# A change to a kernel

A Trainium2 kernel in Tile. Each change is traced through the code before it is run; then its result is given, and at the end why.

## The inputs

From the reference program:

~~~python
D_MODEL = 1024
BATCH = 1
SEQ = 512
DEPTH = 1
DEC_BATCH = 8
DEC_SEQ = 4
PAST_LEN = 4096
PAGE_SIZE = 128
N_ATT_HEADS = 4
QK_DIM = 64
V_DIM = 2 * QK_DIM
ATT_WIDTH = N_ATT_HEADS * V_DIM
GMLP_WIDTH = D_MODEL - ATT_WIDTH
N_GMLP_GROUPS = 4
GMLP_GROUP_CH = GMLP_WIDTH // N_GMLP_GROUPS
GMLP_CHUNK = 128
MIX_WIDTH = ATT_WIDTH + GMLP_WIDTH
Q_COLS = N_ATT_HEADS * 2 * QK_DIM
IN_COLS = 2 * Q_COLS + ATT_WIDTH + 2 * GMLP_WIDTH
D_FF = 4 * D_MODEL
Q_BLOCK = 128
EPS = 1e-6
kernel_name = "hymba_diffattn_chunkgmlp_decode_step"
_first_inputs = setup_inputs
_narrow_inputs = setup_inputs
~~~

The reference program's inputs, by name, type and shape:

~~~text
x_prompt: float32 [1, 512, 1024]
x_sample: float32 [8, 4, 1024]
cache_k: float32 [1, 320, 128, 4, 2, 64]
cache_v: float32 [1, 320, 128, 4, 128]
page_table: int32 [8, 32]
norm_mix: float32 [1, 1024]
w_in: float32 [1, 1024, 2560]
q_gain: float32 [1, 64]
k_gain: float32 [1, 64]
lambda_q1: float32 [1, 64]
lambda_k1: float32 [1, 64]
lambda_q2: float32 [1, 64]
lambda_k2: float32 [1, 64]
subln_gain: float32 [1, 128]
gv_gain: float32 [1, 4, 128]
w_spatial: float32 [1, 4, 128, 128]
b_spatial: float32 [1, 4, 128]
w_out: float32 [1, 1024, 1024]
norm_ffn: float32 [1, 1024]
w_up: float32 [1, 1024, 4096]
w_down: float32 [1, 4096, 1024]
~~~

## The kernel

This version passes the check below. Parts that the changes do not touch are left out, as marked.

~~~python
from contextlib import ExitStack
import concourse.bass as bass
import concourse.tile as tile
from concourse import mybir
from concourse._compat import with_exitstack
from concourse.masks import make_identity
F32 = mybir.dt.float32
F32R = mybir.dt.float32r
I32 = mybir.dt.int32
ACTF = mybir.ActivationFunctionType
ALU = mybir.AluOpType
AX = mybir.AxisListType
# ... lines 13 to 15 left out
T = TP + TS
H = 4
NB = 8
NCH = 64
EPS = 1e-6
SCALE = 0.125
LAM_INIT = 0.2
NEG = -1.0e30
G1 = 4
# ... lines 25 to 30 stand in the diff
    tc: tile.TileContext,
    x_prompt, x_sample, cache_k, cache_v, page_table, norm_mix, w_in,
    q_gain, k_gain, lambda_q1, lambda_k1, lambda_q2, lambda_k2,
    subln_gain, gv_gain, w_spatial, b_spatial, w_out, norm_ffn, w_up, w_down,
    y_prompt, y_sample, k_prompt, v_prompt, k_sample, v_sample, gv_sample,
):
    nc = tc.nc
    V, A, PE, G, SP = nc.vector, nc.scalar, nc.tensor, nc.gpsimd, nc.sync
    xp = x_prompt.rearrange("b (n p) d -> p (b n) d", p=128)
    xs_d = x_sample.rearrange("b t d -> (b t) d")
# ... lines 41 to 48 left out
    kp = k_prompt.rearrange("a b (n p) h c d -> p (a b n) (h c d)", p=128)
    vp = v_prompt.rearrange("a b (n p) h d -> p (a b n) (h d)", p=128)
    kso = k_sample.rearrange("a b t h c d -> (a b t) (h c d)")
    vso = v_sample.rearrange("a b t h d -> (a b t) (h d)")
    gso = gv_sample.rearrange("a b t w -> (a b t) w")
    const = ctx.enter_context(tc.tile_pool(name="const", bufs=1))
# ... lines 55 to 74 stand in the diff
        return ap.unsqueeze(1).to_broadcast([n, k, ap.shape[-1]])
    Thi = big.tile([128, 8, T], F32R, name="Thi")
    Tlo = big.tile([128, 8, T], F32R, name="Tlo")
    R = [big.tile([128, 4 * T], F32, tag=f"r{i}", name=f"r{i}") for i in range(4)]
    qT = R[0][:, 0:2048].rearrange("p (h t) -> p h t", h=4)
    gv = R[1][:, 0:2048].rearrange("p (n c) -> p n c", n=4)
    kT = R[1][:, 0:2048].rearrange("p (h t) -> p h t", h=4)
    vN = R[2][:, 0:2048].rearrange("p (n c) -> p n c", n=4)
    mix = R[3][:, 0:2048].rearrange("p (n c) -> p n c", n=4)
    hN = []
    acc = [R[2 + m // 4][:, (m % 4) * T:(m % 4) * T + T] for m in range(8)]
    ahi = []
    alo = []
    idt = const.tile([128, 128], F32, name="idt")
# ... lines 89 to 92 left out
    strip = const.tile([128, 2, 60], F32, name="strip")
    selb = [const.tile([128, 64], F32, name=f"selb{i}") for i in range(2)]
    mpb = const.tile([128, 4], F32, name="mpb")
    mh = const.tile([128, 4], F32, name="mh")
    maskn = const.tile([64, 32], F32, name="maskn")
    bdm = const.tile([32, 32], F32, name="bdm")
    pf = const.tile([128, 8], F32, name="pf")
    idxK = const.tile([128, NCH], I32, name="idxK")
    idxV = const.tile([128, NCH, 4], I32, name="idxV")
    gcol = const.tile([128, 32], F32, name="gcol")
    bhalf = const.tile([128, 4], F32, name="bhalf")
    wT = const.tile([128, 4, 128], F32, name="wT")
    wTs = const.tile([32, 4, 32], F32, name="wTs")
    bsr = const.tile([32, 20], F32, name="bsr")
    qg = const.tile([128, 64], F32, name="qg")
# ... lines 108 to 117 stand in the diff
    kTs = smp.tile([128, 4, 32], F32, name="kTs")
    mixs = smp.tile([32, 512], F32, name="mixs")
    gvs = smp.tile([32, 512], F32, tag="gvs", name="gvs")
    On = smp.tile([64, 512], F32, name="On")
    oacc = smp.tile([64, 512], F32, name="oacc")
    ml = smp.tile([64, 32], F32, name="ml")
    WL = []
    for c0 in (0, 256, 2048, 2304, 1536, 1792, 512, 768, 1024, 1280):
        for hf in range(2):
            WL.append(wi[:, 4 * hf:4 * hf + 4, c0:c0 + 256])
    def add_wo():
        for c0 in range(0, 1024, 256):
            for hf in range(2):
                WL.append(wo[:, 4 * hf:4 * hf + 4, c0:c0 + 256])
# ... lines 132 to 140 left out
    for g in range(G1):
        if g == G1 - 1:
            seq.append(("wos", 0))
            add_wo()
        seq.append(("prompt", g))
        add_group(g)
    ex = list(range(G1))
    for g in range(G1, NG):
        if ex:
            seq.append(("sample", ex[0]))
            add_group(ex.pop(0))
        seq.append(("joint", g))
        add_group(g)
    raws = {}
    cvt = {}
    st = {"raw": 0, "cv": 0, "use": 0}
# ... lines 157 to 163 stand in the diff
    def w_conv():
        i = st["cv"]
        if i < len(WL):
            raw = raws.pop(i)
            hi = wp.tile([128, 4, 256], F32R, tag="wh", name="wh")
            lo = wp.tile([128, 4, 256], F32R, tag="wl", name="wl")
            A.copy(out=hi, in_=raw)
            V.tensor_tensor(out=lo, in0=raw, in1=hi, op=ALU.subtract)
            cvt[i] = (hi, lo)
            st["cv"] += 1
            w_issue()
    def w_get():
# ... lines 176 to 240 stand in the diff
    def packed(hiw, low, kts, ps, first, last):
        for i, (a, b) in enumerate(kts):
# ... lines 243 to 282 stand in the diff
        make_identity(nc, idt)
        G.iota(F[:, 1].rearrange("p (a b) -> p a b", b=32), pattern=[[1, 4], [0, 32]], **kw)
        G.iota(F[:, 2].rearrange("p (a b) -> p a b", b=8), pattern=[[0, 16], [1, 8]], **kw)
        G.iota(F[:, 3].rearrange("p (a b c) -> p a b c", b=4, c=8), pattern=[[0, 4], [1, 4], [0, 8]], **kw)
        G.iota(F[:, 4].rearrange("p (a b c) -> p a b c", b=8, c=4), pattern=[[0, 4], [1, 8], [0, 4]], **kw)
        G.iota(F[:, 5], pattern=[[1, 128]], **kw)
        G.iota(F[:, 6].rearrange("p (a b) -> p a b", b=4), pattern=[[0, 32], [1, 4]], **kw)
        G.memset(strip, 0.0)
        G.memset(ones, 1.0)
        G.memset(causal, 0.0)
        G.affine_select(out=causal, in_=causal, pattern=[[-1, 128]], compare_op=ALU.is_ge, fill=NEG, base=0,
                        channel_multiplier=1)
        ss = rms_scale([xs], 32)
        V.scalar_tensor_tensor(out=xs, in0=xs, scalar=ss[:32, 0:1], in1=gm[0:32], op0=ALU.mult, op1=ALU.mult)
        ps = dt_()
        for k in range(8):
            PE.transpose(ps[:, 32 * k:32 * k + 32], xs[:, 128 * k:128 * k + 128], idt[:32, :32])
        pack(ps[:, 0:256].rearrange("p (k t) -> p k t", k=8), 8)
        for half in range(2):
            ps = dt_()
            n = 4 if half == 0 else 1
            for i in range(n):
                PE.transpose(ps[:, 128 * i:128 * i + 128], F[:, 4 * half + i], idt)
            V.tensor_copy(out=pf[:, 4 * half:4 * half + n], in_=ps.rearrange("p (f m) -> p f m", f=4)[:, 0:n, 0])
        f32_, fq, f8, fpb, fb4 = (pf[:, i:i + 1] for i in range(5))
        for q in range(4):
            V.tensor_scalar(out=idxK[32 * q:32 * q + 32, :], in0=ptb[32 * q:32 * q + 32, :, q], scalar1=32.0,
                            scalar2=pf[32 * q:32 * q + 32, 0:1], op0=ALU.mult, op1=ALU.add)
        vc = st_()
        V.scalar_tensor_tensor(out=vc[:, 0:1], in0=f32_, scalar=4.0, in1=fq, op0=ALU.mult, op1=ALU.add)
# ... lines 313 to 320 stand in the diff
        V.tensor_scalar(out=mh, in0=F[:, 5, 0:4], scalar1=fq, scalar2=None, op0=ALU.is_equal)
        V.tensor_scalar(out=strip[:, :, 28:32], in0=F[:, 2, 0:8].rearrange("p (c t) -> p c t", c=2), scalar1=f8,
                        scalar2=None, op0=ALU.is_equal)
        V.tensor_scalar(out=Em, in0=F[:, 6, 0:32], scalar1=pf[:, 7:8], scalar2=None, op0=ALU.is_equal)
        V.tensor_scalar(out=bdm, in0=F[0:32, 4, 0:32], scalar1=pf[0:32, 4:5], scalar2=None, op0=ALU.is_equal)
        V.tensor_scalar(out=maskn, in0=F[0:64, 4, 0:32], scalar1=pf[0:64, 4:5], scalar2=None, op0=ALU.is_equal)
        V.scalar_tensor_tensor(out=maskn, in0=F[0:64, 5, 0:32], scalar=pf[0:64, 0:1], in1=maskn, op0=ALU.is_le,
                               op1=ALU.mult)
        V.tensor_scalar(out=maskn, in0=maskn, scalar1=-1.0, scalar2=-NEG, op0=ALU.add, op1=ALU.mult)
        return xt, gm, gsrc, lt, wsn
    def setup2(gsrc, lt, wsn):
        ps = dt_()
        PE.transpose(ps[:, 0:32], gsrc[0:32, 0:128], idt[:32, :32])
        V.tensor_copy(out=gcol, in_=ps[:, 0:32])
        V.tensor_scalar(out=bhalf, in0=gcol[:, 16:20], scalar1=0.5, scalar2=None, op0=ALU.mult)
        V.tensor_scalar(out=sg, in0=sg, scalar1=1.0 - LAM_INIT, scalar2=None, op0=ALU.mult)
        V.tensor_tensor(out=lt[:, 0:128], in0=lt[:, 0:128], in1=lt[:, 128:256], op=ALU.mult)
        e = st_()
        V.tensor_reduce(out=e[:, 0:2], in_=lt[:, 0:128].rearrange("p (a d) -> p a d", a=2), axis=AX.X, op=ALU.add)
        A.activation(out=e[:, 0:2], in_=e[:, 0:2], func=ACTF.Exp)
        V.scalar_tensor_tensor(out=neglam, in0=e[:, 1:2], scalar=-LAM_INIT, in1=e[:, 0:1], op0=ALU.add,
                               op1=ALU.subtract)
        V.memset(lamsgn[0:32], 1.0)
        V.tensor_copy(out=lamsgn[32:64], in_=neglam[32:64])
        ps = dt_()
        for g in range(4):
            PE.transpose(ps[:, 128 * g:128 * g + 128], wsn[:, 128 * g:128 * g + 128], idt)
        A.activation(out=wT.rearrange("p g t -> p (g t)"), in_=ps, func=ACTF.Copy, scale=0.5)
        G.affine_select(out=wT, in_=wT, pattern=[[0, 4], [1, 128]], compare_op=ALU.is_ge, fill=0.0, base=0,
                        channel_multiplier=-1)
        er = st_()
        wsr = zt_()
        V.tensor_copy(out=wsr[:, 0:16].rearrange("p (g t) -> p g t", g=4), in_=wT[:, :, 0:4])
        V.tensor_copy(out=wsr[:, 16:20], in_=bhalf)
        ps = dt_()
        mm(ps[0:32, 0:20], Em, wsr[:, 0:20], True, True)
        V.tensor_copy(out=bsr, in_=ps[0:32, 0:20])
        for g in range(4):
            V.tensor_tensor(out=wTs[:, g].rearrange("p (b t) -> p b t", b=8),
                            in0=bc(bsr[:, 4 * g:4 * g + 4], 32, 8),
                            in1=bdm.rearrange("p (b t) -> p b t", b=8), op=ALU.mult)
# ... lines 362 to 367 left out
    Ob = {}
    aux = {}
    def gK(n):
        if n < NCH:
            t = kvp.tile([128, 2048], F32, tag="kraw", name="kraw", bufs=2)
# ... lines 373 to 381 stand in the diff
                vr[n, q] = t
    def k_tr(n):
        m, jj = divmod(n, 2)
        if jj == 0:
# ... lines 386 to 393 stand in the diff
                    out=t[32 * q:32 * q + 32].rearrange("p (h x e) m -> p h x e m", x=2, e=2)[:, :, c, :, 8 * q + 4 * c:8 * q + 4 * c + 4],
                    in_=qT4.rearrange("p (h x e) m -> p h x e m", x=2, e=2)[:, :, c, :, 4 * b:4 * b + 4])
    def scores(m):
        b, pj = divmod(m, 4)
        if pj == 0:
            qz_fill(b)
        if pj % 2 == 0:
            Sb[b, pj // 2] = psx.tile([128, 512], F32, tag="S", name="S", bufs=2)
        S = Sb[b, pj // 2]
        kt = ktp.pop(m)
# ... lines 404 to 410 stand in the diff
            V.tensor_reduce(out=a[:, k:k + 1], in_=Sb[b, k], axis=AX.X, op=ALU.max)
        V.tensor_tensor(out=a[:, 0:1], in0=a[:, 0:1], in1=a[:, 1:2], op=ALU.max)
        V.tensor_scalar(out=a[:, 4:8], in0=mpb, scalar1=a[:, 0:1], scalar2=None, op0=ALU.mult)
        aux[b] = a
    def sm2(b):
        a = aux.pop(b)
        ps = dt_()
        mm(ps[:, 0:4], Rm, a[:, 4:8], True, True)
        mc = smp.tile([128, 4], F32, tag="mc", name="mc", bufs=2)
        V.tensor_reduce(out=mc[:, 0:1], in_=ps[:, 0:4], axis=AX.X, op=ALU.max)
        V.tensor_scalar(out=mc[:, 1:2], in0=mc[:, 0:1], scalar1=-SCALE, scalar2=None, op0=ALU.mult)
        P = kvp.tile([128, 1024], F32, tag="pp", name="P")
        for k in range(2):
            A.activation(out=P[:, 512 * k:512 * k + 512], in_=Sb.pop((b, k)), func=ACTF.Exp, bias=mc[:, 1:2],
                         scale=SCALE, accum_out=mc[:, 2 + k:3 + k])
        V.tensor_tensor(out=mc[:, 2:3], in0=mc[:, 2:3], in1=mc[:, 3:4], op=ALU.add)
        lm = smp.tile([128, 8], F32, tag="lm", name="lm", bufs=2)
        V.tensor_scalar(out=lm[:, 0:4], in0=mh, scalar1=mc[:, 2:3], scalar2=None, op0=ALU.mult)
        V.tensor_scalar(out=lm[:, 4:8], in0=mh, scalar1=mc[:, 0:1], scalar2=0.25, op0=ALU.mult, op1=ALU.mult)
        Pt[b] = P
        aux[b] = lm
    def ptr(b, k):
        if k == 0:
            PTt[b] = kvp.tile([128, 8, 4, 4, 8], F32, tag="ptt", name="PT")
        ps = dt_()
        for i in range(4):
            n = 4 * k + i
            PE.transpose(ps[:, 128 * i:128 * i + 128], Pt[b][:, 128 * n:128 * n + 128], idt)
        pv = ps.rearrange("p (n h q x) -> p n h q x", n=4, h=4, q=4)
        for i in range(4):
            dst = PTt[b][:, 4 * k + i].rearrange("p q h x -> p h q x")
            if i % 2:
                A.copy(out=dst, in_=pv[:, i])
            else:
                V.tensor_copy(out=dst, in_=pv[:, i])
    def av(n):
        b, j = divmod(n, 8)
        if j == 0:
# ... lines 449 to 454 stand in the diff
                        in0=Ob.pop(b).rearrange("p (h d) -> p h d", h=4),
# ... lines 456 to 462 stand in the diff
        ps = dt_()
        mm(ps[0:64, :], sel, om[:, 0:512], True, True)
        ps2 = dt_()
        mm(ps2[0:64, 0:8], sel, lm, True, True)
        if b == 0:
            V.tensor_copy(out=oacc, in_=ps[0:64, :])
            V.tensor_copy(out=ml[:, 0:8], in_=ps2[0:64, 0:8])
        else:
            V.tensor_tensor(out=oacc, in0=oacc, in1=ps[0:64, :], op=ALU.add)
            V.tensor_tensor(out=ml[:, 0:8], in0=ml[:, 0:8], in1=ps2[0:64, 0:8], op=ALU.add)
    micro = []
    for n in range(NCH + LAG + 1):
        a, c = [], []
        if n >= 2 and n % 2 == 0 and n <= NCH:
            a.append((scores, (n // 2 - 1,)))
# ... lines 478 to 489 stand in the diff
                a.append((fin1, (m // 8,)))
                c.append((fin2, (m // 8,)))
        if n >= 8 and n % 8 == 1 and n < NCH + 8:
            a.append((ptr, ((n - 9) // 8, 0)))
            c.append((ptr, ((n - 9) // 8, 1)))
        if n < NCH:
            c.append((k_tr, (n,)))
        if n >= 8 and n % 8 == 0 and n <= NCH:
            c.append((sm2, (n // 8 - 1,)))
        d = 0.5 if (n < LAG or n >= NCH) else 1.0
        micro.append((d / 2, a))
        micro.append((d / 2, c))
    kv = {"i": 0, "t": 0.0, "on": False, "q": False}
    TAU = [5.0]
    def pump(dt):
        if not kv["on"]:
            return
        kv["t"] += dt
        while kv["i"] < len(micro) and kv["t"] >= micro[kv["i"]][0] * TAU[0]:
            w, fs = micro[kv["i"]]
            if not kv["q"] and any(f is scores for f, _ in fs):
                kv["t"] = w * TAU[0]
                break
            kv["t"] -= w * TAU[0]
# ... lines 514 to 534 stand in the diff
        V.tensor_tensor(out=Tlo[:, k0:k0 + 4, 128 * t:128 * t + 128], in0=psv, in1=hi, op=ALU.subtract)
    def optB(ps, t, hiw, low, half):
        tok = slice(128 * t, 128 * t + 128)
        for b in range(4):
            k = 4 * half + b
            mm(ps, Thi[:, k, tok], hiw[:, b, :], half == 0 and b == 0, False)
            mm(ps, Thi[:, k, tok], low[:, b, :], False, False)
            mm(ps, Tlo[:, k, tok], hiw[:, b, :], False, half == 1 and b == 3)
    def tr_pair(zn, n, dst, scale):
        ps = dt_()
        for j in range(2):
            PE.transpose(ps[:, 128 * j:128 * j + n], zn[:n, 128 * j:128 * j + 128], idt[:n, :n])
        psv = ps[:, 0:256].rearrange("p (j t) -> p j t", j=2)[:, :, 0:n]
        if scale is None:
# ... lines 549 to 654 stand in the diff
        ps = dt_()
        psv = ps[0:64, 0:128].rearrange("p (h s) -> p h s", h=4)
        for c in range(2):
            for h in range(4):
                mm(psv[32 * c:32 * c + 32, h, :], qTs[64 * c:64 * c + 64, h, :], kTs[64 * c:64 * c + 64, h, :], True, True)
        pn = tt_()
        pv = pn[0:64, 0:128].rearrange("p (h s) -> p h s", h=4)
        V.tensor_tensor(out=pv, in0=psv, in1=bc(maskn, 64, 4), op=ALU.add)
        V.tensor_reduce(out=ml[:, 8:12], in_=pv, axis=AX.X, op=ALU.max)
        V.tensor_tensor(out=pv, in0=pv, in1=ml[:, 8:12].unsqueeze(2).to_broadcast([64, 4, 32]), op=ALU.subtract)
        A.activation(out=pn[0:64, 0:128], in_=pn[0:64, 0:128], func=ACTF.Exp, scale=SCALE)
        V.tensor_reduce(out=ml[:, 12:16], in_=pv, axis=AX.X, op=ALU.add)
        yield 1.0
        ps = dt_()
# ... lines 669 to 671 left out
        A.copy(out=pT[0:32], in_=ps[0:32, 0:256])
        yield 0.5
        ps = dt_()
        for h in range(4):
            mm(ps[0:64, 128 * h:128 * h + 128], pT[0:32, 64 * h:64 * h + 64], vs[:, 128 * h:128 * h + 128], True, True)
        A.copy(out=On, in_=ps[0:64, :])
        yield 1.0
    def attn_a(i, h):
        nk = 128 * (i + 1)
        tok = slice(128 * i, 128 * i + 128)
        S = [dt_(), dt_()]
# ... lines 683 to 689 left out
        V.tensor_scalar(out=a[:, 0:2], in0=a[:, 0:2], scalar1=-SCALE, scalar2=None, op0=ALU.mult)
        for c in range(2):
            A.activation(out=P[c][:, 0:nk], in_=S[c][:, 0:nk], func=ACTF.Exp, bias=a[:, c:c + 1], scale=SCALE,
                         accum_out=a[:, 2 + c:3 + c])
        V.reciprocal(out=a[:, 2:4], in_=a[:, 2:4])
        V.tensor_tensor(out=a[:, 3:4], in0=a[:, 3:4], in1=neglam, op=ALU.mult)
        V.tensor_scalar(out=P[0][:, 0:nk], in0=P[0][:, 0:nk], scalar1=a[:, 2:3], scalar2=None, op0=ALU.mult)
        V.scalar_tensor_tensor(out=P[0][:, 0:nk], in0=P[1][:, 0:nk], scalar=a[:, 3:4], in1=P[0][:, 0:nk],
                               op0=ALU.mult, op1=ALU.add)
        aux["a", i, h] = P[0]
    def attn_b(i, h):
        a = aux.pop(("a", i, h))
        ps = dt_()
        for s in range(i + 1):
            PE.transpose(ps[:, 128 * s:128 * s + 128], a[:, 128 * s:128 * s + 128], idt)
        at = tt_()
        A.copy(out=at[:, 0:128 * (i + 1)], in_=ps[:, 0:128 * (i + 1)])
        aux["at", i, h] = at
    def subln(o, n, done):
        cat = tt_()
        cv_ = cat[:n, 0:512]
        A.copy(out=cv_, in_=o)
        sq = tt_()
        sv = sq[:n, 0:512]
# ... lines 714 to 720 stand in the diff
                V.scalar_tensor_tensor(out=cv_[:, hs], in0=cv_[:, hs], scalar=ss[:n, h:h + 1], in1=sg[:n],
                                       op0=ALU.mult, op1=ALU.mult)
            done(cat)
        later(go)
    def attn_c(i, h):
        at = aux.pop(("at", i, h))
        if h == 0:
            aux["oa"] = psx.tile([128, 512], F32, tag="oa", name="oa")
        o = aux["oa"]
        for s in range(i + 1):
            mm(o[:, 128 * h:128 * h + 128], at[:, 128 * s:128 * s + 128], vN[:, s, 128 * h:128 * h + 128], s == 0, s == i)
        if h == 3:
            def go(cat):
                for k0, src in ((0, cat[:, 0:512]), (4, mix[:, i, :])):
                    ps = dt_()
                    for k in range(4):
                        PE.transpose(ps[:, 128 * k:128 * k + 128], src[:, 128 * k:128 * k + 128], idt)
                    split(ps.rearrange("p (k t) -> p k t", k=4), k0, i)
# ... lines 739 to 755 left out
        for _ in range(3):
            flush()
    def out_proj():
# ... lines 759 to 761 left out
        for p in range(4):
            A_, B_ = w_get(), w_get()
# ... lines 764 to 776 left out
        ss = rms_scale(hN, 128)
# ... lines 778 to 782 left out
        V.tensor_copy(out=rb[:, 0:512], in_=psr)
# ... lines 784 to 796 left out
        A.copy(out=acc[m][:, tok], in_=ps[:, 0:n])
        tmp = tt_()
        V.scalar_tensor_tensor(out=tmp[:, 0:n], in0=ps[:, 0:n], scalar=gcol[:, 8 + m:9 + m], in1=rb[:, 0:n],
                               op0=ALU.mult, op1=ALU.mult)
        A.copy(out=Thi[:, m, tok], in_=tmp[:, 0:n])
        V.tensor_tensor(out=Tlo[:, m, tok], in0=tmp[:, 0:n], in1=Thi[:, m, tok], op=ALU.subtract)
# ... lines 803 to 850 left out
    def finish(dp):
# ... lines 852 to 861 left out
        ps = dt_()
# ... lines 863 to 865 left out
        cols = slice(256 * dp, 256 * dp + 256)
        V.tensor_tensor(out=z[0:32], in0=ps[0:32, 0:256], in1=aux["ysum"][:, cols], op=ALU.add)
        SP.dma_start(out=ys[:, cols], in_=z[0:32])
    def ffn_sample(g, first):
# ... lines 870 to 874 left out
        for pr in range(2):
# ... lines 876 to 880 left out
            zs = combine(ps)
            V.tensor_scalar(out=zs[0:32], in0=zs[0:32], scalar1=0.0, scalar2=None, op0=ALU.max)
            V.tensor_tensor(out=zs[0:32], in0=zs[0:32], in1=zs[0:32], op=ALU.mult)
            def go(pr=pr, zs=zs):
                ps = dt_()
                for j in range(2):
                    PE.transpose(ps[:, 32 * j:32 * j + 32], zs[0:32, 128 * j:128 * j + 128], idt[:32, :32])
                psv = ps[:, 0:64].rearrange("p (j t) -> p j t", j=2)
                A.copy(out=apk[:, 2 * pr:2 * pr + 2, 0:32], in_=psv)
                V.tensor_tensor(out=apk[:, 2 * pr:2 * pr + 2, 32:64], in0=psv, in1=apk[:, 2 * pr:2 * pr + 2, 0:32],
                                op=ALU.subtract)
            yield 1.7
            go()
        for dp in range(4):
# ... lines 895 to 900 left out
            cols = slice(256 * dp, 256 * dp + 256)
# ... lines 902 to 909 left out
    def sample_merge():
# ... lines 911 to 913 left out
        V.tensor_tensor(out=mx, in0=ml[:, 4:8], in1=ml[:, 8:12], op=ALU.max)
        V.tensor_tensor(out=w[:, 4:8], in0=ml[:, 4:8], in1=mx, op=ALU.subtract)
        V.tensor_tensor(out=w[:, 8:12], in0=ml[:, 8:12], in1=mx, op=ALU.subtract)
        A.activation(out=w[:, 4:12], in_=w[:, 4:12], func=ACTF.Exp, scale=SCALE)
        V.tensor_tensor(out=w[:, 12:16], in0=w[:, 4:8], in1=ml[:, 0:4], op=ALU.mult)
        V.tensor_tensor(out=w[:, 16:20], in0=w[:, 8:12], in1=ml[:, 12:16], op=ALU.mult)
        V.tensor_tensor(out=w[:, 12:16], in0=w[:, 12:16], in1=w[:, 16:20], op=ALU.add)
        V.reciprocal(out=w[:, 12:16], in_=w[:, 12:16])
        V.tensor_scalar(out=w[:, 12:16], in0=w[:, 12:16], scalar1=lamsgn, scalar2=None, op0=ALU.mult)
        for k in range(2):
            V.tensor_tensor(out=w[:, 4 + 4 * k:8 + 4 * k], in0=w[:, 4 + 4 * k:8 + 4 * k], in1=w[:, 12:16], op=ALU.mult)
        for k, src in enumerate((oacc, On)):
            sv = src.rearrange("p (h d) -> p h d", h=4)
            V.tensor_tensor(out=sv, in0=sv, in1=w[:, 4 + 4 * k:8 + 4 * k].unsqueeze(2).to_broadcast([64, 4, 128]),
                            op=ALU.mult)
        V.tensor_tensor(out=oacc, in0=oacc, in1=On, op=ALU.add)
        t = tt_()
        A.copy(out=t[0:32, 0:512], in_=oacc[32:64])
        V.tensor_tensor(out=t[0:32, 0:512], in0=oacc[0:32], in1=t[0:32, 0:512], op=ALU.add)
        subln(t[0:32, 0:512], 32, cat_sample)
    def cat_sample(cat):
        ps = dt_()
        for k in range(8):
            src = cat[0:32, 128 * k:128 * k + 128] if k < 4 else mixs[:, 128 * k - 512:128 * k - 384]
            PE.transpose(ps[:, 32 * k:32 * k + 32], src, idt[:32, :32])
        pack(ps[:, 0:256].rearrange("p (k t) -> p k t", k=8), 8)
    def out_sample():
        xs = smp.tile([32, 1024], F32, tag="xs", name="hs")
        SP.dma_start(out=xs, in_=xs_d)
        for p in range(4):
            A_, B_ = w_get(), w_get()
# ... lines 945 to 949 left out
            zs = combine(ps)
            cols = slice(256 * p, 256 * p + 256)
            V.tensor_tensor(out=xs[:, cols], in0=xs[:, cols], in1=zs[0:32], op=ALU.add)
            yield 1.7
        ss = rms_scale([xs], 32)
        def go():
            dg = zt_()
            V.tensor_scalar(out=dg[0:32, 0:32], in0=idt[0:32, 0:32], scalar1=ss[0:32, 0:1], scalar2=None, op0=ALU.mult)
            ps = dt_()
            mm(ps[:, 0:32], ones[0:32, :], dg[0:32, 0:32], True, True)
            rb = zt_()
            V.tensor_copy(out=rb[:, 0:32], in_=ps[:, 0:32])
            ps = dt_()
            for m in range(8):
                PE.transpose(ps[:, 32 * m:32 * m + 32], xs[:, 128 * m:128 * m + 128], idt[:32, :32])
            for m in range(8):
                h_split(ps[:, 32 * m:32 * m + 32], m, rb, slice(512, 544), 32)
            V.tensor_copy(out=spk[:, :, 0:32], in_=Thi[:, :, 512:544])
            V.tensor_copy(out=spk[:, :, 32:64], in_=Tlo[:, :, 512:544])
        later(go)
    def drive(gen):
        for cost in gen:
            pump(cost)
# ... lines 973 to 982 stand in the diff
        nf = [0]
        for kind, g in seq:
            if kind == "prompt":
                gen = ffn(g, False, False)
                for i, cost in enumerate(gen):
                    pump(cost)
                    if i == 2:
                        flush()
            elif kind == "wos":
                while kv["i"] < len(micro):
                    pump(1.0)
                sample_merge()
                flush()
# ... lines 996 to 1007 left out
def kernel(**inputs):
# ... lines 1009 to 1015 left out
    for name in _INS:
        a = _np.ascontiguousarray(inputs[name])
        arrays[f"in_{name}_dram"] = a
        args.append(nc.dram_tensor(f"in_{name}_dram", a.shape, _mybir.dt.from_np(a.dtype), kind="ExternalInput").ap())
    for i, (shape, dtype) in enumerate(_OUTS):
        dt = _mybir.dt.from_np(_np.dtype(dtype))
        args.append(nc.dram_tensor(f"out_{i}_dram", shape, dt, kind="ExternalOutput").ap())
# ... lines 1023 to 1026 left out
~~~

## The check

Each version is built for the chip and then run in the instruction-level simulator with its race detector on. The run must end, and the outputs must be finite and agree with the reference within bounds. A version can fail by a data race, a semaphore race, a deadlock, NaN or inf, wrong values, a read of memory that it has not written, or a refusal by the build. The simulator fills memory that was never written with NaN and refuses most reads of bytes that still belong to an earlier tile. Tile gives a tile its slot at its first write; tiles of one tag take their slots in the order in which the code first writes them, while other ready work may be reordered; a deadlock over slots is found when the kernel is built. The race detector takes semaphore waits and drains, with what follows from them, as order. Queue order serves between TensorE's matmuls and transposes, except in the row-tile case below; on another engine it does not order a compute instruction's write after an earlier compute instruction's read, whatever the distance. It also counts as data races, when nothing orders them, two engines on one PSUM bank and 32-partition quadrant, reads included; two matmuls from different row tiles of one tiling mode into one bank and quadrant; and two Pool instructions in which different Q7 cores both read or both write the same 16 partitions, the cores being counted from each operand's start partition. A wait on an engine's compute instruction covers its earlier compute instructions. Most reads of SBUF or PSUM bytes last written under another tensor's name are refused, padding included.

## Change 1, to the kernel above

~~~diff
--- before.py
+++ after.py
@@ -25,6 +25,8 @@
 NG = 8
 LAG = 10
 VB = 8
+RAWB = 2
+NQZ = 1
 @with_exitstack
 def kernel_body(
     ctx: ExitStack,
@@ -55,20 +57,28 @@
     big = ctx.enter_context(tc.tile_pool(name="big", bufs=1))
     smp = ctx.enter_context(tc.tile_pool(name="smp", bufs=1))
     tp = ctx.enter_context(tc.tile_pool(name="tp", bufs=5))
-    zp = ctx.enter_context(tc.tile_pool(name="zp", bufs=10))
+    zp = ctx.enter_context(tc.tile_pool(name="zp", bufs=4))
     sm = ctx.enter_context(tc.tile_pool(name="sm", bufs=12))
     wp = ctx.enter_context(tc.tile_pool(name="wp", bufs=3))
     kvp = ctx.enter_context(tc.tile_pool(name="kvp", bufs=1))
     psd = ctx.enter_context(tc.tile_pool(name="psd", bufs=4, space=bass.MemoryType.PSUM))
     psx = ctx.enter_context(tc.tile_pool(name="psx", bufs=1, space=bass.MemoryType.PSUM))
-    def dt_(n=512):
-        return psd.tile([128, 512], F32, tag="d", name="d")
+    ring = {"i": 0, "tags": ("d",)}
+    def dt_():
+        tags = ring["tags"]
+        tag = tags[ring["i"] % len(tags)]
+        ring["i"] += 1
+        if tag == "d":
+            return psd.tile([128, 512], F32, tag="d", name="d")
+        return psx.tile([128, 512], F32, tag=tag, name=tag, bufs=2 if tag == "S" else 1)
     def tt_():
         return tp.tile([128, T], F32, tag="t", name="t")
     def zt_():
         return zp.tile([128, 256], F32, tag="z", name="z")
+    def zn_():
+        return zp.tile([128, 256], F32, tag="zn", name="zn", bufs=8)
     def st_():
-        return sm.tile([128, 8], F32, tag="s", name="s")
+        return sm.tile([128, 24], F32, tag="s", name="s")
     def mm(out, lhsT, rhs, start, stop):
         PE.matmul(out, lhsT=lhsT, rhs=rhs, start=start, stop=stop)
     def bc(ap, n, k):
@@ -108,10 +118,10 @@
     kg = const.tile([128, 64], F32, name="kg")
     sg = const.tile([128, 128], F32, name="sg")
     gg = R[3][:, 0:512]
-    nhalf = const.tile([128, 8], F32, name="nhalf")
+    ssb = [const.tile([128, 24], F32, name=f"ssb{i}") for i in range(2)]
     neglam = const.tile([128, 1], F32, name="neglam")
     lamsgn = const.tile([64, 1], F32, name="lamsgn")
-    qz = [const.tile([128, 16, 32], F32, name=f"qz{i}") for i in range(2)]
+    qz = [const.tile([128, 16, 32], F32, name=f"qz{i}") for i in range(NQZ)]
     spk = smp.tile([128, 8, 64], F32R, name="spk")
     qT4 = smp.tile([32, 16, 32], F32, name="qT4")
     qTs = smp.tile([128, 4, 32], F32, name="qTs")
@@ -157,7 +167,7 @@
     def w_issue():
         i = st["raw"]
         if i < len(WL):
-            t = wp.tile([128, 4, 256], F32, tag="raw", name="raw", bufs=2)
+            t = wp.tile([128, 4, 256], F32, tag="raw", name="raw", bufs=RAWB)
             SP.dma_start(out=t, in_=WL[i])
             raws[i] = t
             st["raw"] += 1
@@ -176,65 +186,71 @@
         i = st["use"]
         st["use"] += 1
         return cvt.pop(i)
-    pend = []
-    def later(fn):
-        pend.append(fn)
+    pend = [[] for _ in range(8)]
+    def later(fn, d=1):
+        pend[d - 1].append(fn)
     def flush():
-        todo, pend[:] = pend[:], []
+        todo = pend.pop(0)
+        pend.append([])
         for fn in todo:
             fn()
-    def rstd_from(ss, n, k, eps=EPS):
-        V.tensor_scalar(out=ss[:n, 0:k], in0=ss[:n, 0:k], scalar1=eps, scalar2=None, op0=ALU.add)
-        G.tensor_tensor(out=ss[:n, 0:k], in0=ss[:n, 0:k], in1=nhalf[:n, 0:k], op=ALU.pow)
+    def rsqrt(x, eps):
+        n, k = x.shape
+        a, b = st_(), st_()
+        y, t = a[:n, 0:k], b[:n, 0:k]
+        yi = y.bitcast(I32)
+        V.tensor_scalar(out=x, in0=x, scalar1=eps, scalar2=None, op0=ALU.add)
+        V.tensor_scalar(out=yi, in0=x.bitcast(I32), scalar1=1, scalar2=None, op0=ALU.logical_shift_right)
+        V.tensor_scalar(out=yi, in0=yi, scalar1=-1.0, scalar2=float(0x5F3759DF), op0=ALU.mult, op1=ALU.add)
+        for i in range(3):
+            V.tensor_tensor(out=t, in0=y, in1=y, op=ALU.mult)
+            V.scalar_tensor_tensor(out=t, in0=t, scalar=-0.5, in1=x, op0=ALU.mult, op1=ALU.mult)
+            V.scalar_tensor_tensor(out=x if i == 2 else y, in0=t, scalar=1.5, in1=y, op0=ALU.add, op1=ALU.mult)
+    def rms_stat(src, n, ss, col):
+        t = tt_()
+        for k in range(2):
+            A.activation(out=t[:n, 0:512], in_=src[:, 512 * k:512 * k + 512], func=ACTF.Square, scale=1.0 / 32.0,
+                         accum_out=ss[:n, col + k:col + k + 1])
     def rms_scale(srcs, n):
         ss = st_()
+        m = len(srcs)
         for i, src in enumerate(srcs):
-            for k in range(2):
-                j = tt_()
-                A.activation(out=j[:n, 0:512], in_=src[:, 512 * k:512 * k + 512], func=ACTF.Square, scale=1.0 / 32.0,
-                             accum_out=ss[:n, 4 * k + i:4 * k + i + 1])
-        m = len(srcs)
-        V.tensor_tensor(out=ss[:n, 0:m], in0=ss[:n, 0:m], in1=ss[:n, 4:4 + m], op=ALU.add)
-        rstd_from(ss, n, m)
+            rms_stat(src, n, ss, 4 + 2 * i)
+        sv = ss[:n, 4:4 + 2 * m].rearrange("p (m k) -> p m k", k=2)
+        V.tensor_tensor(out=ss[:n, 0:m], in0=sv[:, :, 0], in1=sv[:, :, 1], op=ALU.add)
+        rsqrt(ss[:n, 0:m], EPS)
         return ss
-    def head_norm(ps, n, gain, done):
-        zn = zt_()
+    def head_stat(ps, n, ss):
+        zn = zn_()
         A.copy(out=zn[:n], in_=ps)
         sq = zt_()
         A.activation(out=sq[:n], in_=ps, func=ACTF.Square, scale=SCALE)
-        ss = st_()
-        V.tensor_reduce(out=ss[:n, 0:4], in_=sq[:n].rearrange("p (g d) -> p g d", g=4), axis=AX.X, op=ALU.add)
-        rstd_from(ss, n, 4)
-        def go():
-            zv = zn[:n].rearrange("p (g d) -> p g d", g=4)
-            V.tensor_tensor(out=zv, in0=zv, in1=ss[:n, 0:4].unsqueeze(2).to_broadcast([n, 4, 64]), op=ALU.mult)
-            if gain is not None:
-                V.tensor_tensor(out=zv, in0=zv, in1=bc(gain[:n], n, 4), op=ALU.mult)
-            done(zn)
-        later(go)
+        V.tensor_reduce(out=ss, in_=sq[:n].rearrange("p (g d) -> p g d", g=4), axis=AX.X, op=ALU.add)
+        return zn
+    def head_norm(zn, n, ss, gain):
+        zv = zn[:n].rearrange("p (g d) -> p g d", g=4)
+        V.tensor_tensor(out=zv, in0=zv, in1=ss.unsqueeze(2).to_broadcast([n, 4, 64]), op=ALU.mult)
+        if gain is not None:
+            V.tensor_tensor(out=zv, in0=zv, in1=bc(gain[:n], n, 4), op=ALU.mult)
     def gelu2(ps, n):
         c = zt_()
         A.activation(out=c[:n], in_=ps, func=ACTF.Square)
         V.scalar_tensor_tensor(out=c[:n], in0=c[:n], scalar=1.0 / 0.044715, in1=ps, op0=ALU.add, op1=ALU.mult)
         A.activation(out=c[:n], in_=c[:n], func=ACTF.Tanh, scale=0.7978845608028654 * 0.044715)
-        g2 = zt_()
+        g2 = zn_()
         V.scalar_tensor_tensor(out=g2[:n], in0=c[:n], scalar=1.0, in1=ps, op0=ALU.add, op1=ALU.mult)
         return g2
-    def gv_norm(ps, n, g0, dst, done=None):
+    def gv_stat(ps, n, ss):
         g2 = gelu2(ps, n)
         sq = zt_()
         A.activation(out=sq[:n], in_=g2[:n], func=ACTF.Square, scale=128.0 ** -0.5)
-        ss = st_()
-        V.tensor_reduce(out=ss[:n, 0:2], in_=sq[:n].rearrange("p (g d) -> p g d", g=2), axis=AX.X, op=ALU.add)
-        rstd_from(ss, n, 2, 4.0 * EPS)
-        def go():
-            for j in range(2):
-                V.scalar_tensor_tensor(out=dst[:, (g0 + j) * 128:(g0 + j) * 128 + 128],
-                                       in0=g2[:n, j * 128:j * 128 + 128], scalar=ss[:n, j:j + 1],
-                                       in1=gg[:n, (g0 + j) * 128:(g0 + j) * 128 + 128], op0=ALU.mult, op1=ALU.mult)
-            if done is not None:
-                done()
-        later(go)
+        V.tensor_reduce(out=ss, in_=sq[:n].rearrange("p (g d) -> p g d", g=2), axis=AX.X, op=ALU.add)
+        return g2
+    def gv_norm(g2, n, ss, g0, dst):
+        for j in range(2):
+            cs = slice((g0 + j) * 128, (g0 + j) * 128 + 128)
+            V.scalar_tensor_tensor(out=dst[:, cs], in0=g2[:n, j * 128:j * 128 + 128], scalar=ss[:, j:j + 1],
+                                   in1=gg[:n, cs], op0=ALU.mult, op1=ALU.mult)
     def pack(psv, n):
         A.copy(out=spk[:, 0:n, 0:32], in_=psv)
         V.tensor_tensor(out=spk[:, 0:n, 32:64], in0=psv, in1=spk[:, 0:n, 0:32], op=ALU.subtract)
@@ -243,40 +259,43 @@
             for w, rhs in enumerate((hiw, low)):
                 mm(ps, spk[:, a, :], rhs[:, b, :], first and i == 0 and w == 0, last and i == len(kts) - 1 and w == 1)
     def combine(ps):
-        zs = zt_()
+        zs = zn_()
         A.copy(out=zs[0:32], in_=ps[32:64, 0:256])
         V.tensor_tensor(out=zs[0:32], in0=ps[0:32, 0:256], in1=zs[0:32], op=ALU.add)
         return zs
     def setup():
         ptb = R[2].bitcast(I32)[:, 0:256].rearrange("p (n q) -> p n q", q=4)
+        xs = smp.tile([32, 1024], F32, tag="xs", name="xs")
+        gm = kvp.tile([128, 1024], F32, tag="pp", name="gm")
+        xt = kvp.tile([128, 4, 1024], F32, tag="kt", name="xt")
+        gsrc = R[3][:, 512:640]
+        lt = R[3][:, 640:896]
+        wsn = R[3][:, 896:1408]
+        SP.dma_start(out=xs, in_=xs_d)
+        SP.dma_start(out=gm, in_=norm_mix.to_broadcast([128, 1024]))
+        w_issue()
         SP.dma_start(out=ptb, in_=page_table.rearrange("b l -> (b l)").unsqueeze(0).to_broadcast([128, 256]).rearrange("p (n q) -> p n q", q=4))
-        xs = smp.tile([32, 1024], F32, tag="xs", name="xs")
-        SP.dma_start(out=xs, in_=xs_d)
-        for _ in range(2):
-            w_issue()
-        gm = kvp.tile([128, 1024], F32, tag="pp", name="gm")
-        SP.dma_start(out=gm, in_=norm_mix.to_broadcast([128, 1024]))
-        SP.dma_start(out=qg, in_=q_gain.to_broadcast([128, 64]))
-        xt = kvp.tile([128, 4, 1024], F32, tag="kt", name="xt")
+        w_issue()
         for t in range(4):
             SP.dma_start(out=xt[:, t, :], in_=xp[:, t, :])
-        gsrc = R[3][:, 512:640]
-        G.memset(gsrc[0:32, 0:128], 0.0)
-        SP.dma_start(out=gsrc[0:8, 0:128], in_=norm_mix.rearrange("a (k p) -> (a k) p", p=128))
-        SP.dma_start(out=gsrc[8:16, 0:128], in_=norm_ffn.rearrange("a (k p) -> (a k) p", p=128))
-        SP.dma_start(out=gsrc[16:20, 0:128], in_=b_spatial.rearrange("a g t -> (a g) t"))
+            if t == 1 and RAWB > 2:
+                w_issue()
+        SP.dma_start(out=qg, in_=q_gain.to_broadcast([128, 64]))
+        G.memset(gsrc[0:32, :], 0.0)
+        SP.dma_start(out=gsrc[0:8, :], in_=norm_mix.rearrange("a (k p) -> (a k) p", p=128))
+        SP.dma_start(out=gsrc[8:16, :], in_=norm_ffn.rearrange("a (k p) -> (a k) p", p=128))
+        SP.dma_start(out=gsrc[16:20, :], in_=b_spatial.rearrange("a g t -> (a g) t"))
         SP.dma_start(out=gsrc[20:21, 0:64], in_=q_gain)
         SP.dma_start(out=gsrc[20:21, 64:128], in_=q_gain)
+        SP.dma_start(out=wsn.rearrange("p (g s) -> p g s", g=4), in_=w_spatial.rearrange("a g t s -> t (a g) s"))
         SP.dma_start(out=kg, in_=k_gain.to_broadcast([128, 64]))
         SP.dma_start(out=gg, in_=gv_gain.rearrange("a g c -> a (g c)").to_broadcast([128, 512]))
         SP.dma_start(out=sg, in_=subln_gain.to_broadcast([128, 128]))
-        lt = R[3][:, 640:896]
         for i, lv in enumerate((lambda_q1, lambda_q2, lambda_k1, lambda_k2)):
             SP.dma_start(out=lt[:, 64 * i:64 * i + 64], in_=lv.to_broadcast([128, 64]))
-        wsn = R[3][:, 896:1408]
-        SP.dma_start(out=wsn[:, 0:512].rearrange("p (g s) -> p g s", g=4), in_=w_spatial.rearrange("a g t s -> t (a g) s"))
         F = R[2][:, 256:1152].rearrange("p (f m) -> p f m", f=7)
-        G.memset(nhalf, -0.5)
+        for t in ssb:
+            G.memset(t, 1.0)
         kw = dict(base=0, channel_multiplier=0, allow_small_or_imprecise_dtypes=True)
         G.iota(pf[:, 7:8], pattern=[[0, 1]], base=0, channel_multiplier=1, allow_small_or_imprecise_dtypes=True)
         G.iota(F[:, 0].rearrange("p (a b) -> p a b", b=32), pattern=[[0, 4], [1, 32]], **kw)
@@ -313,8 +332,8 @@
         V.tensor_scalar(out=idxV, in0=ptb, scalar1=128.0, scalar2=vc[:, 0:1], op0=ALU.mult, op1=ALU.add)
         gK(0)
         gK(1)
-        for _ in range(2):
-            w_conv()
+        gV(0)
+        gV(1)
         V.tensor_scalar(out=Rm, in0=F[:, 2], scalar1=f8, scalar2=None, op0=ALU.is_equal)
         V.scalar_tensor_tensor(out=Rm, in0=F[:, 1], scalar=fq, in1=Rm, op0=ALU.is_equal, op1=ALU.mult)
         V.tensor_scalar(out=mpb, in0=F[:, 5, 0:4], scalar1=fpb, scalar2=None, op0=ALU.is_equal)
@@ -373,9 +392,9 @@
             G.indirect_dma_start(out=t, out_offset=None, in_=ck,
                                  in_offset=bass.IndirectOffsetOnAxis(ap=idxK[:, n:n + 1], axis=0))
             kr[n] = t
-    def gV(n, qs=range(4)):
+    def gV(n):
         if n < NCH:
-            for q in qs:
+            for q in range(4):
                 t = kvp.tile([128, 512], F32, tag="v", name="v", bufs=VB)
                 G.indirect_dma_start(out=t, out_offset=None, in_=cv,
                                      in_offset=bass.IndirectOffsetOnAxis(ap=idxV[:, n, q:q + 1], axis=0))
@@ -386,8 +405,9 @@
             ktp[m] = kvp.tile([128, 2, 16, 4, 32], F32, tag="kt", name="kt")
         V.transpose(out=ktp[m][:, jj].rearrange("p f i s -> p i f s"),
                     in_=kr.pop(n).rearrange("p (i f d) -> p i f d", i=4, f=16))
+        gK(n + 2)
     def qz_fill(b):
-        t = qz[b % 2]
+        t = qz[b % NQZ]
         for q in range(4):
             for c in range(2):
                 V.tensor_copy(
@@ -404,7 +424,7 @@
         for s in range(4):
             for h in range(4):
                 mm(S[32 * h:32 * h + 32, 256 * (pj % 2):256 * (pj % 2) + 256].rearrange("p (j x) -> p j x", j=2),
-                   qz[b % 2][:, 4 * h + s, :], kt[:, :, 4 * h + s].rearrange("p j i s -> p j (i s)"), s == 0, s == 3)
+                   qz[b % NQZ][:, 4 * h + s, :], kt[:, :, 4 * h + s].rearrange("p j i s -> p j (i s)"), s == 0, s == 3)
     def sm1(b):
         a = st_()
         for k in range(2):
@@ -449,6 +469,7 @@
             Ob[b] = psx.tile([128, 512], F32, tag="O", name="O")
         for q in range(4):
             mm(Ob[b][32 * q:32 * q + 32, :], PTt[b][:, j, q].rearrange("p h x -> p (h x)"), vr.pop((n, q)), j == 0, j == 7)
+        gV(n + 2)
     def fin1(b):
         om = tt_()
         V.tensor_tensor(out=om[:, 0:512].rearrange("p (h d) -> p h d", h=4),
@@ -456,7 +477,7 @@
                         in1=mpb.unsqueeze(2).to_broadcast([128, 4, 128]), op=ALU.mult)
         aux["om", b] = om
         sel = selb[b % 2]
-        G.tensor_copy(out=sel.rearrange("p (c m) -> p c m", c=2), in_=strip[:, :, 28 - 4 * b:60 - 4 * b])
+        V.tensor_copy(out=sel.rearrange("p (c m) -> p c m", c=2), in_=strip[:, :, 28 - 4 * b:60 - 4 * b])
     def fin2(b):
         om, lm = aux.pop(("om", b)), aux.pop(b)
         sel = selb[b % 2]
@@ -478,12 +499,6 @@
             if n % 8 == 0:
                 a.append((sm1, (n // 8 - 1,)))
         m = n - LAG
-        if 1 <= n < NCH:
-            a.append((gK, (n + 1,)))
-        if 0 < m + 2 < NCH + 1 and m >= 0:
-            c.append((gV, (m + 2, (0, 1))))
-        if m >= 1:
-            a.append((gV, (m + 1, (2, 3))))
         if 0 <= m < NCH:
             a.append((av, (m,)))
             if m % 8 == 7:
@@ -514,21 +529,16 @@
             kv["i"] += 1
             for f, args in fs:
                 f(*args)
-    def x_prompt_norm(xt, gm):
-        ss = rms_scale([xt[:, t, :] for t in range(4)], 128)
-        for t in qz:
-            G.memset(t, 0.0)
-        gV(0)
-        gV(1)
-        for t in range(4):
-            V.scalar_tensor_tensor(out=xt[:, t, :], in0=xt[:, t, :], scalar=ss[:, t:t + 1], in1=gm, op0=ALU.mult,
-                                   op1=ALU.mult)
-            for hf in range(2):
-                ps = dt_()
-                for k in range(4):
-                    kk = 4 * hf + k
-                    PE.transpose(ps[:, 128 * k:128 * k + 128], xt[:, t, 128 * kk:128 * kk + 128], idt)
-                split(ps.rearrange("p (k t) -> p k t", k=4), 4 * hf, t)
+    def x_tile(xt, gm, t):
+        ss = rms_scale([xt[:, t, :]], 128)
+        V.scalar_tensor_tensor(out=xt[:, t, :], in0=xt[:, t, :], scalar=ss[:, 0:1], in1=gm, op0=ALU.mult,
+                               op1=ALU.mult)
+        for hf in range(2):
+            ps = dt_()
+            for k in range(4):
+                kk = 4 * hf + k
+                PE.transpose(ps[:, 128 * k:128 * k + 128], xt[:, t, 128 * kk:128 * kk + 128], idt)
+            split(ps.rearrange("p (k t) -> p k t", k=4), 4 * hf, t)
     def split(psv, k0, t):
         hi = Thi[:, k0:k0 + 4, 128 * t:128 * t + 128]
         A.copy(out=hi, in_=psv)
@@ -549,106 +559,117 @@
             A.copy(out=dst, in_=psv)
         else:
             A.activation(out=dst, in_=psv, func=ACTF.Copy, scale=scale)
-    def post_sample(kind, p, ps):
-        zs = combine(ps)
-        src = zs[0:32]
+    def finish_piece(kind, p, ss, items):
         cols = slice(256 * p, 256 * p + 256)
-        if kind == "q":
-            def done(zn):
-                V.transpose(out=qT4[:, 8 * p:8 * p + 8, :], in_=zn[0:32].rearrange("p (f d) -> p f d", f=8))
+        w = 4 if kind in "qk" else 2
+        n = max(i[1] for i in items)
+        def stat():
+            rsqrt(ss[:n, 0:w * len(items)], EPS if kind in "qk" else 4.0 * EPS)
+        def norm(i):
+            z, n, t = items[i]
+            sc = ss[:n, w * i:w * i + w]
+            if kind == "g":
+                if t < 4:
+                    gv_norm(z, n, sc, 2 * p, gv[:, t, :])
+                else:
+                    gv_norm(z, n, sc, 2 * p, gvs)
+                    SP.dma_start(out=gso[:, cols], in_=gvs[:, cols])
+                return
+            gain = kg if kind == "k" else (qg if t == 4 else None)
+            head_norm(z, n, sc, gain)
+            if kind == "k":
+                SP.dma_start(out=kp[:, t, cols] if t < 4 else kso[:, cols], in_=z[:n])
+            if kind == "q" and t == 4:
+                V.transpose(out=qT4[:, 8 * p:8 * p + 8, :], in_=z[0:32].rearrange("p (f d) -> p f d", f=8))
                 kv["q"] = p == 1
-                later(lambda: tr_pair(zn, 32, qTs[:, 2 * p:2 * p + 2, :], None))
-            head_norm(src, 32, qg, done)
-        elif kind == "k":
-            def done(zn):
-                SP.dma_start(out=kso[:, cols], in_=zn[0:32])
-                later(lambda: tr_pair(zn, 32, kTs[:, 2 * p:2 * p + 2, :], None))
-            head_norm(src, 32, kg, done)
+        def tr(i):
+            z, n, t = items[i]
+            if kind == "g":
+                return
+            dst = (qT if kind == "q" else kT)[:, 2 * p:2 * p + 2, 128 * t:128 * t + 128] if t < 4 else \
+                (qTs if kind == "q" else kTs)[:, 2 * p:2 * p + 2, :]
+            tr_pair(z, n, dst, gcol[:, 20:21] if kind == "q" and t < 4 else None)
+        later(stat)
+        for i in range(len(items)):
+            later(lambda i=i: norm(i), 1 + i // 2)
+            later(lambda i=i: tr(i), 2 + i // 2)
+    def post_u(g2, n, p, wts, src, bias, dst):
+        ps = dt_()
+        for j in range(2):
+            g = 2 * p + j
+            mm(ps[:n, 128 * j:128 * j + 128], wts[:, g, :], src[:, 128 * g:128 * g + 128], True, True)
+        for j in range(2):
+            g = 2 * p + j
+            V.scalar_tensor_tensor(out=dst[:, 128 * g:128 * g + 128], in0=ps[:n, 128 * j:128 * j + 128],
+                                   scalar=bias[:, g:g + 1], in1=g2[:n, 128 * j:128 * j + 128],
+                                   op0=ALU.add, op1=ALU.mult)
+    def post(kind, p, t, src, n, ss, items):
+        cols = slice(256 * p, 256 * p + 256)
+        if kind in "qk":
+            i = len(items)
+            items.append((head_stat(src, n, ss[:n, 4 * i:4 * i + 4]), n, t))
         elif kind == "g":
-            gv_norm(src, 32, 2 * p, gvs, lambda: SP.dma_start(out=gso[:, cols], in_=gvs[:, cols]))
+            i = len(items)
+            items.append((gv_stat(src, n, ss[:n, 2 * i:2 * i + 2]), n, t))
         elif kind == "u":
-            g2 = gelu2(src, 32)
-            def go():
-                ps = dt_()
-                for j in range(2):
-                    g = 2 * p + j
-                    mm(ps[0:32, 128 * j:128 * j + 128], wTs[:, g, :], gvs[:, 128 * g:128 * g + 128], True, True)
-                for j in range(2):
-                    g = 2 * p + j
-                    V.scalar_tensor_tensor(out=mixs[:, 128 * g:128 * g + 128], in0=ps[0:32, 128 * j:128 * j + 128],
-                                           scalar=bsr[:, 16 + g:17 + g], in1=g2[0:32, 128 * j:128 * j + 128],
-                                           op0=ALU.add, op1=ALU.mult)
-            later(go)
+            g2 = gelu2(src, n)
+            if t < 4:
+                later(lambda: post_u(g2, 128, p, wT, gv[:, t, :], bhalf, mix[:, t, :]))
+            else:
+                later(lambda: post_u(g2, 32, p, wTs, gvs, bsr[:, 16:20], mixs))
+        elif t < 4:
+            A.copy(out=vN[:, t, cols], in_=src)
+            if p == 1:
+                SP.dma_start(out=vp[:, t, :], in_=vN[:, t, :])
         else:
             vs = aux["vs"]
             V.tensor_copy(out=vs[:, cols], in_=src)
             SP.dma_start(out=vso[:, cols], in_=vs[:, cols])
-    def post_prompt(kind, p, t, ps):
-        cols = slice(256 * p, 256 * p + 256)
-        tok = slice(128 * t, 128 * t + 128)
-        if kind == "q":
-            head_norm(ps, 128, None,
-                      lambda zn: later(lambda: tr_pair(zn, 128, qT[:, 2 * p:2 * p + 2, tok], gcol[:, 20:21])))
-        elif kind == "k":
-            def done(zn):
-                SP.dma_start(out=kp[:, t, cols], in_=zn)
-                later(lambda: tr_pair(zn, 128, kT[:, 2 * p:2 * p + 2, tok], None))
-            head_norm(ps, 128, kg, done)
-        elif kind == "g":
-            gv_norm(ps, 128, 2 * p, gv[:, t, :])
-        elif kind == "u":
-            g2 = gelu2(ps, 128)
-            def go():
-                ps = dt_()
-                for j in range(2):
-                    g = 2 * p + j
-                    mm(ps[:, 128 * j:128 * j + 128], wT[:, g, :], gv[:, t, 128 * g:128 * g + 128], True, True)
-                for j in range(2):
-                    g = 2 * p + j
-                    V.scalar_tensor_tensor(out=mix[:, t, 128 * g:128 * g + 128], in0=ps[:, 128 * j:128 * j + 128],
-                                           scalar=bhalf[:, g:g + 1], in1=g2[:, 128 * j:128 * j + 128],
-                                           op0=ALU.add, op1=ALU.mult)
-            later(go)
-        else:
-            A.copy(out=vN[:, t, cols], in_=ps)
-            if p == 1:
-                SP.dma_start(out=vp[:, t, :], in_=vN[:, t, :])
-    def in_proj(first):
+    def in_proj(xt, gm, between):
         for pi in range(10):
             kind, p = "qgukv"[pi // 2], pi % 2
             if pi == 8:
                 aux["vs"] = smp.tile([32, 512], F32, tag="gvs", name="vs")
             A_, B_ = w_get(), w_get()
-            sps = None
+            ss = ssb[pi % 2]
+            items = []
+            sps = dt_()[0:64, 0:256]
+            packed(*A_, [(b, b) for b in range(4)], sps, True, False)
+            packed(*B_, [(4 + b, b) for b in range(4)], sps, False, True)
+            flush()
+            zs = combine(sps)[0:32]
             if kind == "q":
-                sps = dt_()[0:64, 0:256]
-                packed(*A_, [(b, b) for b in range(4)], sps, True, False)
-                packed(*B_, [(4 + b, b) for b in range(4)], sps, False, True)
-                post_sample(kind, p, sps)
-                if p == 0:
-                    first()
-                    kv["on"] = True
-                flush()
-                yield 1.7
+                s1 = []
+                sst = st_()
+                post(kind, p, 4, zs, 32, sst, s1)
+                finish_piece(kind, p, sst, s1)
+            else:
+                post(kind, p, 4, zs, 32, ss, items)
+            if pi == 0:
+                x_tile(xt, gm, 0)
+                w_conv()
+            yield 1.7
             for t in range(4):
                 ps = dt_()[:, 0:256]
                 optB(ps, t, *A_, 0)
                 if t == 3:
-                    if kind != "q":
-                        sps = dt_()[0:64, 0:256]
-                        packed(*A_, [(b, b) for b in range(4)], sps, True, False)
                     w_conv()
                 optB(ps, t, *B_, 1)
-                if t == 3 and kind != "q":
-                    packed(*B_, [(4 + b, b) for b in range(4)], sps, False, True)
                 if t == 3:
                     w_conv()
                 flush()
-                post_prompt(kind, p, t, ps)
-                if t == 3 and kind != "q":
-                    post_sample(kind, p, sps)
-                yield 2.6 + (1.7 if t == 3 and kind != "q" else 0.0)
-        for _ in range(3):
+                post(kind, p, t, ps, 128, ss, items)
+                if pi == 0:
+                    if t < 3:
+                        x_tile(xt, gm, t + 1)
+                    if t == 0:
+                        between()
+                    if t == 2:
+                        kv["on"] = True
+                if t == 3 and items:
+                    finish_piece(kind, p, ss, items)
+                yield 2.6
+        for _ in range(5):
             flush()
     def new_tokens():
         vs = aux.pop("vs")
@@ -714,7 +735,7 @@
         A.activation(out=sv, in_=o, func=ACTF.Square, scale=128.0 ** -0.5)
         ss = st_()
         V.tensor_reduce(out=ss[:n, 0:4], in_=sv.rearrange("p (h d) -> p h d", h=4), axis=AX.X, op=ALU.add)
-        rstd_from(ss, n, 4)
+        rsqrt(ss[:n, 0:4], EPS)
         def go():
             for h in range(4):
                 hs = slice(128 * h, 128 * h + 128)
@@ -973,10 +994,8 @@
     with tc.manual_schedule():
         xt, gm, gsrc, lt, wsn = setup()
         w_conv()
-        def first():
-            x_prompt_norm(xt, gm)
-            setup2(gsrc, lt, wsn)
-        drive(in_proj(first))
+        w_conv()
+        drive(in_proj(xt, gm, lambda: setup2(gsrc, lt, wsn)))
         drive(new_tokens())
         drive(attention())
         drive(out_proj())
~~~

### Trace

1. The diff, hunk by hunk.
- Constants: `RAWB = 2`, `NQZ = 1`.
- Pools: `z` goes from 10 to 4 buffers. A new tag `zn` has 8 buffers of [128,256]. `st_` widens to 24 columns. `dt_` becomes a ring whose only tag is `d`.
- `nhalf` is replaced by two `ssb` tiles. `qz` shrinks from two tiles to one.
- `pend` becomes eight delay lists, and `later` takes a delay.
- `rstd_from` (Pool `pow`) is replaced by `rsqrt` on VectorE. The head and gv norms are split into stat and norm halves.
- `setup`: DMA order changes, the `nhalf` memset goes, `ssb` memsets come in, and `gV(0)`, `gV(1)` move here.
- `gK(n + 2)` moves into `k_tr`, and `gV(n + 2)` into `av`. The micro list loses both.
- `qz_fill` and `scores` index `b % NQZ`. `fin1` copies `sel` on VectorE.
- `x_prompt_norm` becomes `x_tile`, called once per tile. `post_*` become `post` and `finish_piece`. The driver runs two `w_conv` calls and passes `setup2` as `between`.

2. New tile `ssb`: who writes all of it before `rsqrt` reads it? For kind k there are five items: the sample has 32 rows, the prompt tiles 128. `n = max(...)` is 128 and `stat` covers `ss[:128, 0:20]`, while the sample's `head_stat` wrote only rows 0 to 31 of columns 0 to 3. Rows 32 to 127 of those columns come from `for t in ssb: G.memset(t, 1.0)`, which is in `setup`. Later pieces leave positive values there, so those rows stay finite. For q, `items` holds four 128-row entries (16 columns), and the sample has its own `sst` from `st_()` with 32 rows. Covered.

3. `rsqrt` operands: `a` and `b` are fresh `st_` tiles of 24 columns, and the largest k is 20. `yi` is written by the logical shift over the whole `[:n, 0:k]` before it is read. The multiply by -1 and add of 0x5F3759DF on an int32 view pass through VectorE's fp32 arithmetic, which the Trainium skill's Vector page calls exact only below 2^24. The seed therefore loses low bits, which three Newton passes absorb. On the last pass `x` is input and output of the same element positions. No fault shows.

4. Tag `zn`, 8 buffers: can a 9th be requested before an old one has its last reader? For a k piece, five `zn` tiles stay live after t=3. `norm` runs at flush 1 + i//2 and `tr` at flush 2 + i//2. The next piece flushes once after `packed`, then takes `zs` and a stat tile: 5 + 2 = 7. At t=0 the second flush issues `tr` for items 0 and 1, so two are released in program order before t=0's stat tile. At t=1 items 2 and 3 go, and at t=2 item 4. The count stays at or below 7. The `z` tag now serves short-lived scratch (`sq`, `c`), so four suffice there.

5. `kraw` has 2 buffers. `gK(0)` and `gK(1)` run in `setup`. `k_tr(0)` pops tile 0, transposes it, then issues `gK(2)`. The third tile's first write thus follows the reader of the first, and at `k_tr(63)` `gK(65)` is stopped by `n < NCH`. Tag `v` has `VB = 8`: `gV(0)` and `gV(1)` take 4 + 4, and `av(0)` reads its four before `gV(2)`. Eight slots balance exactly.

6. Moved reads in `setup2`: it now runs after the first prompt matmuls (t == 0 of pi 0). `gcol` is used by the prompt q `tr`, queued at t == 3, after `between()`. `wsn` lies in R[3] columns 896 to 1407, and `mix` overwrites R[3] only from the u pieces (pi 6). The order is kept.

7. Removed block `x_prompt_norm` carried more than the norm: `for t in qz: G.memset(t, 0.0)` and the two `gV` calls. The `gV` calls reappear in `setup`. Does the `qz` memset reappear? The new `x_tile` has `rms_scale`, the scaling, transposes and `split` only. The setup hunk has memsets for `gsrc` and `ssb`, and the unchanged lines have `strip`, `ones` and `causal`. Neither `in_proj` nor the driver touches `qz`. The six left-out lines 362 to 367 belong to the unchanged text, whose printed zeroing was the removed one.

8. Does anything need those zeros? `qz[0]` is [128,16,32]. `qz_fill(0)` at q=0, c=0 writes partitions 0 to 31, the f values with x=0, columns 0 to 3. At q=0, c=1 it writes the f values with x=1, columns 4 to 7. In general it writes columns 8q+4c to 8q+4c+3. On partitions 0 to 31 and f=0, only columns 0 to 3 of 32 are ever written. At q=3, c=1 the columns are 28 to 31 on partitions 96 to 127. So one eighth of the tile is written and seven eighths are not.

9. The reader: `scores(0)` issues `mm(S[32 * h:...], qz[b % NQZ][:, 4 * h + s, :], ...)`, which takes all 128 partitions and all 32 columns as the stationary operand. The zeros were what made the operand block-diagonal. Do later fills cover the gap? The written positions depend on q and c, not on b, so b=1 to 7 rewrite the same eighth. With a single `qz` tile from the `bufs=1` const pool, nothing else writes those bytes.

10. Consequence: the first `scores(0)` matmul, run once `kv["q"]` is set, reads never-written SBUF holding the simulator's NaN fill. Any NaN entry spoils its S row in every column, then `sm1`'s maximum, P, `oacc` and `y_sample`.

11. Remaining places. Reusing one `qz` for every b makes `qz_fill(1)` wait for the b=0 matmuls, which is a tracked dependency and emitted in that order. `sel` written on VectorE and read by TensorE is a cross-engine dependency that Tile orders.

12. Weighing: the space changes are modest, and no deadlock or build refusal was found. The missing zeroing of `qz` is certain on every schedule and is met at the first score matmul. The forecast is a failure by a read of never-written memory; the same fault could instead be reported as the NaN it brings in.

Verdict before the run: it reads memory that it has not written, or goes out of bounds (chance of passing: 4 in 100).

### Result

The version read memory that it had not written, or went out of bounds.

~~~text
RuntimeError: Attempt to read data for sbuf tensor qz0_118 (id: 39) accessed memory that's partially uninitialized
~~~

## Trying a fix

Steps 7 to 10 found this fault: `qz0_118` is the single `qz` tile, and "partially uninitialized" fits step 8's one eighth written by `qz_fill`. The repair must zero it before `qz_fill(0)`; `setup`, beside the `ssb` memsets, precedes every pump.

~~~diff
--- before.py
+++ after.py
@@ -297,4 +297,6 @@
         for t in ssb:
             G.memset(t, 1.0)
+        for t in qz:
+            G.memset(t, 0.0)
         kw = dict(base=0, channel_multiplier=0, allow_small_or_imprecise_dtypes=True)
         G.iota(pf[:, 7:8], pattern=[[0, 1]], base=0, channel_multiplier=1, allow_small_or_imprecise_dtypes=True)
~~~

The memset writes all 128 partitions and 512 columns of the tile before any fill, so every stationary operand is fully written and block-diagonal. Each fill rewrites the same positions, so one zeroing serves all eight batches. No tile or slot is added, and the Pool write and VectorE fills form a tracked dependency. What remains is a second fault after the first scores, in the unrun attention or feed-forward part. Chance of passing: 85 in 100.

The patched version passed the check.

The run confirms the cause: with `qz` zeroed in `setup` the check passes; the patched version was not run on a chip. The patch cures the fault, since every element that `scores` reads is now written, and it gives up no part of the change: `NQZ = 1` and the split into `x_tile` stay. The printed code shows no other place to mend. Its one hunk was tested alone.

## Why change 1 failed

The rule that decides the case comes from the check: a matmul's read of an operand not fully written is refused. Before the change, `for t in qz: G.memset(t, 0.0)` in `x_prompt_norm` wrote both tiles whole ahead of the first fill.

The fault is real on a chip too (not run): the matmul computes `lhsT.T @ rhs`, so leftover SBUF bytes would enter the scores.

The trace in hindsight. The forecast was right, and steps 7 to 9 decided it.

Step 6 is false in "only from the u pieces (pi 6)": with `"qgukv"[pi // 2]` the u pieces are pi 4 and 5. `wsn` is still read earlier, in `between()` at pi 0.

Step 2 is false in that rows 32 to 127 "come from" the `ssb` memset when a k piece reads them: the q pieces (pi 0 and 1) had by then written columns 0 to 15 of both `ssb` tiles on all 128 rows. Its conclusion, that those rows are written and finite, stands.

Step 7 leaned on the left-out lines 362 to 367 holding no zeroing, a guess that the message bears out. The result settles step 12's doubt: the read was refused before any NaN was reported. The trace named no second fault, and the patched version met none.

To carry over. When a block is deleted or split up, list every write it held, initial memsets included, and for each tile filled only in part compare the filled positions with the full range that its readers, a matmul or any other instruction, take.
